# A change to a kernel

A Trainium2 kernel in raw Bass. Each change is traced through the code before it is run; then its result is given, and at the end why.

## The inputs

From the reference program:

~~~python
D_MODEL = 2048
BATCH = 1
SEQ = 256
DEPTH = 2
GRID_W = 64
HEAD_DIM = 128
A_HEADS = 8
A_KV_HEADS = 2
B_HEADS = 4
B_Q_LORA = 512
B_KV_LORA = 256
B_NOPE = 128
B_ROPE = 64
B_V = 128
C_HEADS = 4
WIN_ROWS = 8
WIN_COLS = 16
D_MIX = A_HEADS * HEAD_DIM + B_HEADS * B_V + C_HEADS * HEAD_DIM
Q_BLOCK = 128
ROPE_THETA = 10000.0
NORM_EPS = 1e-6
IN_SPLITS = (
    A_HEADS * HEAD_DIM,
    A_KV_HEADS * HEAD_DIM,
    A_KV_HEADS * HEAD_DIM,
    A_HEADS * HEAD_DIM,
    B_Q_LORA,
    B_KV_LORA,
    B_ROPE,
    B_HEADS * B_V,
    C_HEADS * HEAD_DIM,
    C_HEADS * HEAD_DIM,
    C_HEADS * HEAD_DIM,
    C_HEADS * HEAD_DIM,
)
D_IN = sum(IN_SPLITS)
DEPTH_2 = 1
MIX_WIDTH = D_MODEL
NSA_HEAD_DIM = 64
NSA_HEADS = (MIX_WIDTH // 2) // NSA_HEAD_DIM
NSA_KV_HEADS = max(1, NSA_HEADS // 4)
NSA_GROUP = NSA_HEADS // NSA_KV_HEADS
NSA_WIDTH = NSA_HEADS * NSA_HEAD_DIM
NSA_KV_WIDTH = NSA_KV_HEADS * NSA_HEAD_DIM
CMP_LEN = 32
CMP_STRIDE = 16
CMP_HIDDEN = 128
EPS = 1e-6
def setup_inputs(seed=0):
    out = dict(first_inputs(seed))
    for name, value in second_inputs(seed + 1).items():
        if name != "x":
            out[name + "_2"] = value
    return out
def setup_inputs(seed=0):
    import zlib
    import numpy as np
    out = dict(_drawn_inputs(seed))
    spreads = {}
    factors = {'b_q_norm': 2.673,
     'b_ada_2': 7.85,
     'g_norm_mix_2': 8.0,
     'g_norm_ffn_2': 26.553,
     'g_norm_final_2': 8.058,
     'cmp_pe_k_2': 8.0,
     'cmp_pe_v_2': 43.693,
     'cmp_k_w1_2': 3.299,
     'cmp_k_w2_2': 3.147,
     'g_nsa_out_2': 64.0,
     'g_ret_out_2': 8.0,
     'peer_u_2': 2.669}
    for name, (base, spread) in spreads.items():
        noise = np.random.default_rng([zlib.crc32(name.encode()), seed]).standard_normal(out[name].shape)
        drawn = base * np.exp(spread * noise) if base else spread * noise
        out[name] = __import__('jax').numpy.asarray(drawn.astype(out[name].dtype))
    for name, factor in factors.items():
        out[name] = (out[name] * factor).astype(out[name].dtype)
    return out
~~~

## The kernel

This version passes the check below. Parts that the changes do not touch are left out, as marked.

~~~python
from contextlib import ExitStack
import numpy as np
import concourse.bass as bass
from concourse import mybir
P = 128
F32 = mybir.dt.float32
F32R = mybir.dt.float32r
BF16 = mybir.dt.bfloat16
U32 = mybir.dt.uint32
ALU = mybir.AluOpType
ACT = mybir.ActivationFunctionType
AX = mybir.AxisListType.X
SEQ, DM = 256, 2048
T = SEQ // P
KD = DM // P
LAYERS = 2
HD = 128
# ... lines 18 to 20 left out
NSA_HEADS, NSA_D = 16, 64
CMP_LEN, CMP_STRIDE = 32, 16
NCMP = (SEQ - CMP_LEN) // CMP_STRIDE + 1
# ... lines 24 to 26 left out
MODS = 6
R = 4
UNIT = 2048
TM_G, FM_G, LAT_G, WO_G = 6, 6, 1, 4
LAYER_G = TM_G + FM_G + LAT_G + WO_G
TM2_G, FM2_G, CMP_G, WQ_G = 3, 10, 1, 4
G_TM2 = LAYERS * LAYER_G
G_FM2 = G_TM2 + TM2_G
G_CMP = G_FM2 + FM2_G
G_WO2 = G_CMP + CMP_G
G_WQ = G_WO2 + WO_G
G_EXP = G_WQ + WQ_G
PARTS = 4
PART = KEYS // PARTS
PART_G = PART // R
EXPERT_ORDER = ("U0", "U1", "V0", "U2", "V1", "U3", "V2", "V3")
G_OF = {name: G_EXP + i * PART_G for i, name in enumerate(EXPERT_ORDER)}
HALVED = "V2"
PASS_G = PART_G // 2
GROUPS = G_EXP + len(EXPERT_ORDER) * PART_G
BATCH = 8
# ... lines 48 to 50 left out
ADA_TM, ADA_FM, ADA_WO = 20, 20, 16
# ... lines 52 to 55 left out
A_WO2 = A_FM2 + ADA_FM2
assert A_WO2 + ADA_WO2 == ADA_UNITS
MOD_CUTS = (0, A_TM2 // 2, A_WO2 // 2, ADA_UNITS // 2)
A_Q, A_K, A_V, B_CQ, C_V, B_CKV, B_KR, TM_W = 0, 1024, 1280, 1536, 2048, 2560, 2816, 3072
# ... lines 60 to 100 left out
class Steps:
    def __init__(self, eng, sem):
        self.eng, self.sem, self.base, self.n = eng, sem, 0, 0
    def region(self, base):
        self.base, self.n = base, 0
    def __call__(self, ins):
        ins.then_inc(self.sem, 1)
# ... lines 108 to 114 stand in the diff
ACTS = WL + 2 * UNIT
GATE_PARTS = 3
TOKEN_COLS = 128
def block(nc, stream, ada, cond, small, const1, const2, decays, keys, nbr_bias, g_post, g_final, x, out):
# ... lines 119 to 121 left out
    def sem(name):
        return ctx.enter_context(nc.semaphore(name))
    with ctx:
        X = sb("X", [P, T, DM])
# ... lines 126 to 128 left out
        mod = sb("mod", [P, MODS * KD])
        mod_parts = sb("mod_parts", [P, ADA_UNITS])
        gsc = sb("gsc", [P, 2, KD])
        stat = sb("stat", [P, 384])
# ... lines 133 to 148 left out
        hh, hl = hhl[:, :, 0, :], hhl[:, :, 1, :]
        wh, wl = sb("wh", [P, 2, UNIT], F32R), sb("wl", [P, 2, UNIT], F32R)
        act_e = [sb("act0", [P, PART, SEQ]), sb("act1", [P, PART, SEQ])]
        ps = ctx.enter_context(nc.psum_tensor("ps", [P, 8, 512], F32))
        def area(at, *dims, buf=BIG):
            n = int(np.prod(dims))
            v = buf[:, at:at + n]
            if len(dims) == 1:
                return v
            names = "abcd"[:len(dims)]
            spec = "p (" + " ".join(names) + ") -> p " + " ".join(names)
            return v.rearrange(spec, **dict(zip(names, dims)))
# ... lines 161 to 166 left out
        Xn = area(ACTS, T, DM)
        hT = area(ACTS + 6144, KD, SEQ)
        Y = area(ACTS, T, DM)
        crow = area(256, 2, ADA_UNIT)
        PT = area(ACTS, T, TM_W)
        PF = area(ACTS + 6144, FM_C, SEQ)
        OT = PF[:, 0:KD, :]
# ... lines 174 to 186 left out
        gpost = area(ACTS + 6144 + KD * SEQ, DM)
        lsquares = area(ROT, T, 512)
# ... lines 189 to 199 left out
        OT2 = [PF2[:, NQ:NQ + 8, :], PF2[:, RG:RG + 8, :]]
# ... lines 201 to 238 left out
        ss2, rstd2 = stat[:, 0:2], stat[:, 2:4]
# ... lines 240 to 242 left out
        ms2 = stat[:, 140:142]
        gw = area(144, T, NGATE, buf=stat)
        cmx, crs = stat[:, 240:272], stat[:, 272:304]
# ... lines 246 to 251 stand in the diff
        a_ready = [sem(f"a_ready{s}") for s in range(2)]
        a_used = sem("a_used")
        loaded, cond_ready = sem("loaded"), sem("cond_ready")
# ... lines 255 to 265 stand in the diff
        qk_ready, tr_full, tr_done, lt_done = sem("qk_ready"), sem("tr_full"), sem("tr_done"), sem("lt_done")
        lat_done, qpe_ready, kpe_full, kpe_done = sem("lat_done"), sem("qpe_ready"), sem("kpe_full"), sem("kpe_done")
# ... lines 268 to 271 left out
        yrs_done = sem("yrs_done")
        pe_passed, pool_passed, dve_passed = sem("pe_passed"), sem("pool_passed"), sem("dve_passed")
# ... lines 274 to 284 left out
        g1_full = sem("g1_full")
# ... lines 286 to 289 left out
        hh_done, hl_done = sem("hh_done"), sem("hl_done")
        nh_done, nl_done = sem("nh_done"), sem("nl_done")
# ... lines 292 to 297 left out
        TM_N = TM_G + WO_G
        N_TM2 = LAYERS * TM_N
        N_WO2 = N_TM2 + TM2_G
        N_FM = LAYERS * FM_G * R
        N_WQ = N_FM + FM2_G * R
        N_U = N_WQ + WQ_G * R
# ... lines 304 to 306 left out
        def _(sp):
# ... lines 308 to 317 left out
            sp.wait_ge(unit_done, G_OF["V3"] * R)
            sp.dma_start(gfin, g_final).then_inc(gfin_ready, 16)
            for t in range(T):
                sp.wait_ge(fin_ready, t + 1)
                sp.dma_start(out[0, t * P:(t + 1) * P, :], X[:, t, :]).then_inc(out_done, 16)
            sp.wait_ge(out_done, 16 * T)
        @blk.tensor
        def _(pe):
# ... lines 326 to 328 left out
            def settle():
                pe.sem_inc(pe_passed, 1)
            def keep_awake(n, bank):
                for _ in range(n):
# ... lines 333 to 341 stand in the diff
                        for kk in range(4):
                            w, k = slice(kk * 512, kk * 512 + cols), 4 * s + kk
                            first, end = k == 0, k == KD - 1
                            o = ps[:, 2 * pair + t, 0:cols]
                            mm(o, hh[:, k, tok], wh[:, s % 2, w], start=first, stop=False)
# ... lines 347 to 356 stand in the diff
                    last = mm(ps[:, 4 + c, 0:SEQ], wl[:, c % 2, w], hh[:, k, :], start=False, stop=(k == KD - 1),
                              skip_group_check=True)
                last.then_inc(unit_done, 1)
            def up_narrow(g, c, n):
# ... lines 361 to 363 left out
                for k in range(KD):
                    w = slice(k * P, (k + 1) * P)
                    mm(o, wh[:, c % 2, w], hh[:, k, :], start=(k == 0), stop=False)
                    mm(o, wh[:, c % 2, w], hl[:, k, :], start=False, stop=False)
# ... lines 368 to 392 stand in the diff
                    for c in range(R):
                        up(l * LAYER_G + i + TM_G, c, l * FM_C + i * R + c)
# ... lines 395 to 411 left out
                def scores(j):
                    i, pair = j // 2, 2 * (j % 2)
# ... lines 414 to 476 left out
                for j in range(ROUNDS):
                    i, pair, buf = j // 2, 2 * (j % 2), j % 2
# ... lines 479 to 491 left out
                    for hh2 in range(2):
                        h = pair + hh2
                        for kt in range(T):
                            v = (PT[:, kt, A_V + i * HD:A_V + (i + 1) * HD] if i < 2 else
                                 vB[:, kt, h * HD:(h + 1) * HD] if i == 2 else
                                 PT[:, kt, C_V + h * HD:C_V + (h + 1) * HD])
                            last = mm(ps[:, 6 + buf, hh2 * SEQ:(hh2 + 1) * SEQ], v, probT[buf][:, hh2, kt, :],
                                      start=(kt == 0), stop=(kt == 1))
# ... lines 500 to 514 stand in the diff
                    last = mm(ps[:, 4, t * NGATE:(t + 1) * NGATE], hT[:, k, t * P:(t + 1) * P],
                              c2("w_gate", KD, NGATE)[:, k, :], start=(k == 0), stop=(k == KD - 1))
# ... lines 517 to 521 left out
            pe.wait_ge(fm_free, N_WQ + R)
            keep_awake(20, 0)
            for w in range(2):
                pe.wait_ge(cin_done, w + 1)
                for u in range(2):
# ... lines 527 to 530 left out
                    last.then_inc(unit_done, 1)
# ... lines 532 to 540 left out
            for t in range(T):
                for h in range(NSA_HEADS):
                    c, half = nsa_chunk(h)
# ... lines 544 to 617 left out
            for kind in range(2):
# ... lines 619 to 622 left out
                for c in range(8):
                    for t in range(T):
                        src = (onsa[:, t * NSA_HEADS + 2 * c:t * NSA_HEADS + 2 * c + 2, :].rearrange("p a b -> p (a b)")
# ... lines 626 to 631 left out
            def gate_row(j, bank):
                for k in range(KD):
                    last = mm(ps[:, bank + k // 4, (k % 4) * P:(k % 4 + 1) * P],
                              mod[:, j * KD + k:j * KD + k + 1].to_broadcast([P, P]), ident, start=True, stop=True)
                return last
# ... lines 637 to 647 stand in the diff
                for j in range(BATCH):
                    at = (j % 4) * TOKEN_COLS
                    last = mm(ps[:, bank + j // 4, at:at + GATE_PARTS * PART], hot1[:, b, j, :],
                              hot2[:, b, :, j, :], start=True, stop=True)
                last.then_inc(g_full, 1)
            def up_quarter(q):
                g0, n0 = G_OF[f"U{q}"], N_U + q * PART
# ... lines 655 to 674 left out
            def down_quarter(q):
# ... lines 676 to 679 left out
                g0 = G_OF[f"V{q}"]
# ... lines 681 to 687 left out
            def down_half_unit(g, c, p, first, last_unit):
# ... lines 689 to 698 left out
                last.then_inc(unit_done, 1)
            def down_halves(q):
                pe.wait_ge(g_used, (q + 1) * PART)
                pe.wait_ge(fm_free, N_U + PARTS * PART + R)
                for p in range(2):
                    g0, n0 = G_OF[HALVED] + p * PASS_G, (q + 1) * PART + p * PASS_G * R
# ... lines 705 to 707 left out
                    def slots(i, first, end):
                        for c in range(R):
                            batch(i * R + (n0 + c), c % 2, 4 * (c % 2) + 2 * (1 - p))
                            down_half_unit(i + g0, c, p, first and c == 0, end and c == R - 1)
                    slots(0, True, False)
# ... lines 713 to 722 stand in the diff
                for j in range(16):
                    last = mm(ps[:, 4 * t + j // 4, (j % 4) * P:(j % 4 + 1) * P], qP[:, j, t * P:(t + 1) * P],
# ... lines 725 to 743 left out
        @blk.scalar
        def _(act):
# ... lines 746 to 767 stand in the diff
                    act.wait_ge(unit_done, g * R + (c - 1))
                return f(blocks(wh[:, c % 2, :], cols), blocks(ring[:, c, :], cols), ACT.Copy)
            def next_high(g, c, free=False, cols=512):
                high(g + (c + 1) // R, (c + 1) % R, free, cols).then_inc(hi_done, 1)
            def rows_slots(dst, g, col, pair, free=False, cols=512, after=512):
                for c in range(R):
                    next_high(g, c, free and c == 0, cols if c < R - 1 else after)
                rows_out(dst, g, col, pair, cols)
            def rows_out(dst, g, col, pair, cols=512):
                act.wait_ge(unit_done, g * R + R)
                f(dst[:, :, bass.ds(col, cols)], ps[:, 2 * pair:2 * pair + 2, 0:cols], ACT.Copy).then_inc(tm_free, 1)
            def up_out(dst, g, c, chunk, func):
                act.wait_ge(unit_done, g * R + (c + 1))
# ... lines 781 to 786 left out
            def half_out(dst, g, c, chunk):
                act.wait_ge(unit_done, g * R + (c + 1))
                f(dst[:, chunk, :], ps[:, 4 + c, SEQ:2 * SEQ], ACT.Copy).then_inc(half_done, 1)
            def shape(dst, n, chunk, func):
                act.wait_ge(fm_free, n + (R + 1))
                act.sem_inc(act_passed, 1)
# ... lines 793 to 796 left out
            f(crow, crow, ACT.Silu).then_inc(c_ready, 1)
            with act.Fori(0, LAYERS) as l:
# ... lines 799 to 812 stand in the diff
                for j in range(FM_C - 1):
                    next_high(l * LAYER_G + (TM_G + j // R), j % R)
# ... lines 815 to 820 left out
                for b in range(0, 5, 2):
                    act.wait_ge(tr_full, 8 * l + (b + 1))
                    f(qkT[:, 2 * b:2 * b + 2, :], ps[:, b, :], ACT.Copy).then_inc(tr_done, 1)
                def exps(j):
                    i, buf = j // 2, j % 2
                    act.wait_ge(nb_done, ROUNDS * l + (j + 1))
                    scale = {0: HD ** -0.5, 1: HD ** -0.5, 2: (HD + 64) ** -0.5, 3: 1.0}[i]
                    for h in range(2):
                        for t in range(T):
                            o = prob[buf][:, h, t, :]
                            src = o if i == 3 else ps[:, 2 * buf + h, t * SEQ:(t + 1) * SEQ]
                            last = f(o, src, ACT.Exp, scale=scale, bias=nb[:, buf, 2 * h + t:2 * h + t + 1],
                                     accum_out=rs[:, buf, 2 * h + t:2 * h + t + 1])
# ... lines 834 to 837 left out
                act.wait_ge(unit_done, gl * R + 1)
                f(qnT, ps[:, 4:6, :], ACT.Copy).then_inc(lat_done, 1)
                act.wait_ge(unit_done, gl * R + 3)
                f(knT, ps[:, 4:6, :], ACT.Copy).then_inc(lat_done, 1)
                act.wait_ge(unit_done, gl * R + 4)
                f(vB, ps[:, 6:8, :], ACT.Copy).then_inc(lat_done, 1)
                act.sem_inc(hi_done, R)
                for j in range(ROUNDS):
                    act.wait_ge(t_full, ROUNDS * l + (j + 1))
                    f(probT[j % 2], ps[:, 4:6, :], ACT.Copy).then_inc(pt_done, 1)
                    if j < ROUNDS - 2:
                        exps(j + 2)
# ... lines 850 to 870 stand in the diff
            f(gw, ps[:, 4, 0:T * NGATE], ACT.Sigmoid).then_inc(gw_done, 1)
# ... lines 872 to 896 left out
            def nexps(i):
                act.wait_ge(n_nb, i + 1)
                for t in range(T):
                    for r in range(4):
                        p = nprob[i % 2][:, r, 0:P] if t == 0 else nprob[i % 2][:, r, P:3 * P]
                        j = 4 * t + r
                        last = f(p, p, ACT.Exp, scale=NSA_D ** -0.5, bias=nb[:, i % 2, j:j + 1],
                                 accum_out=rs[:, i % 2, j:j + 1])
# ... lines 905 to 907 left out
            for i in range(8):
                act.wait_ge(n_t, i + 1)
                f(nprobT[:, 0:2, :], ps[:, 4:6, 0:3 * P], ACT.Copy).then_inc(n_pt, 1)
                if i < 6:
                    nexps(i + 2)
            for i in range(2):
                act.wait_ge(n_pv, 8 + i + 1)
                src = ps[:, 4:6, :].rearrange("p b (r t e) -> p t (b r) e", r=2, t=T)
# ... lines 916 to 918 left out
            for c in range(8):
                act.wait_ge(ot_full, c // 2 + 1)
                f(OT2[0][:, c, :], ps[:, c // 2, (c % 2) * SEQ:(c % 2 + 1) * SEQ], ACT.Copy,
                  scale=c2("g_nsa")[:, c:c + 1]).then_inc(ot_done, 1)
# ... lines 923 to 935 stand in the diff
                f(stage_h[:, c % 2, :], act_e[q % 2][:, chunk, :], ACT.Copy).then_inc(hi_done, 1)
            def high_pair(g, c, chunk):
                high(g, c)
                f(pairs[c % 2][:, 0, :, :], act_e[0][:, bass.ds(chunk, 2), :], ACT.Copy).then_inc(hi_done, 1)
            def down_halves(q):
                for p in range(2):
                    g0 = G_OF[HALVED] + p * PASS_G
# ... lines 943 to 949 left out
                    else:
                        high(G_OF["V3"], 0)
                        act.wait_ge(g_used, PARTS * PART)
                        f(stage_h[:, 0, :], act_e[1][:, 0, :], ACT.Copy).then_inc(hi_done, 1)
# ... lines 954 to 959 left out
            def up_quarter(q):
                g0, dst = G_OF[f"U{q}"], act_e[q % 2]
# ... lines 962 to 1011 left out
            def down_quarter(q):
                g0 = G_OF[f"V{q}"]
# ... lines 1014 to 1036 left out
            act.wait_ge(unit_done, GROUPS * R)
            f(ysum[1][:, 0, :], ps[:, 0:4, :], ACT.Copy).then_inc(y_used, 1)
            act.wait_ge(x_done, T * (LAYERS + 3 + PARTS))
            for t in range(T):
                f(squares[:, t, :], X[:, t, :], ACT.Square, accum_out=ss2[:, t:t + 1]).then_inc(fss_done, 1)
        @blk.gpsimd
        def _(pool):
            steps = Steps(pool, pool_step)
            pl = nc.gpsimd
            def rsqrt(parts, mean, out_ap, signal):
                pool.sem_inc(pool_passed, 1)
                for o, src, n in parts:
                    steps(pl.tensor_scalar(o, src, 1.0 / n, EPS, ALU.mult, ALU.add))
# ... lines 1050 to 1056 stand in the diff
                    for h in range(2):
                        pool.wait_ge(a_used, (first + i) * 2 + (h + 1))
                        pool.sem_inc(pool_passed, 1)
                        pool.dma_start(aring[:, h, :], ada[first + i, h]).then_inc(a_ready[h], 16)
            pool.dma_start(area(C1, CONST1_W), const1).then_inc(c1_ready, 16)
            pool.wait_ge(loaded, 32)
            with pool.Fori(0, LAYERS) as l:
# ... lines 1064 to 1070 left out
                pool.wait_ge(unit_done, l * (LAYER_G * R) + (TM_G + FM_G) * R)
                pool.sem_inc(pool_passed, 1)
# ... lines 1073 to 1076 left out
                pl.tensor_tensor(nb8, nb8, c1("nbr")[:, None, :].to_broadcast([P, 8, SEQ]), ALU.add).then_inc(bias_masked, 1)
                pool.wait_ge(o_done, ROUNDS * (l + 1))
                pool.sem_inc(pool_passed, 1)
                pool.dma_start(gpost, g_post[l]).then_inc(gpost_ready, 16)
# ... lines 1081 to 1091 stand in the diff
            pool.dma_start(area(C2, CONST2_W), const2).then_inc(c2_ready, 16)
            pl.memset(kcz, 0.0).then_inc(zeroed, 1)
            rstd_of(LAYERS, sq_done, prs_done)
            modulation(A_TM2 // 2, ADA_TM2 + ADA_FM2)
            pool.wait_ge(unit_done, G_CMP * R)
            for w in range(2):
                pl.memset(cmp_in[w], 0.0).then_inc(zeroed, 1)
            pl.memset(kz, 0.0).then_inc(zeroed, 1)
# ... lines 1100 to 1102 left out
            pool.wait_ge(nss_done, 1)
            rsqrt([(hs, hs, NSA_D)], hs, cw, nrs_done)
# ... lines 1105 to 1111 stand in the diff
            rsqrt([(ms2, ss2, DM)], ms2, rstd2, frs_done)
        @blk.vector
        def _(dve):
            v = nc.vector
            st = Steps(dve, dve_step)
# ... lines 1117 to 1140 stand in the diff
                return tt(blocks(wl[:, c % 2, :], cols), blocks(ring[:, c, :], cols), blocks(wh[:, c % 2, :].bitcast(F32), cols),
                          ALU.subtract)
            def next_low(g, c, cols=512):
                low(g + (c + 1) // R, (c + 1) % R, cols).then_inc(lo_done, 1)
            def column_sum(dst, n, c, chunk):
                dve.wait_ge(half_done, n + 1)
                tt(dst[:, chunk, :], dst[:, chunk, :], ps[:, 4 + c, 0:SEQ], ALU.add).then_inc(fm_free, 1)
            def modulation(first, j):
                h = j % 2
                dve.wait_ge(a_ready[h], first * 16 + 16 * (j // 2 + 1))
                w = aring[:, h, :]
                stt(w, w, 1.0, crow[:, h, :], ALU.mult, ALU.mult,
                    accum_out=mod_parts[:, bass.ds(first * 2 + j, 1)]).then_inc(a_used, 1)
            def take_modulation(part):
                first, end = MOD_CUTS[part], MOD_CUTS[part + 1]
                cols = slice(first, end)
                pair = mod_parts[:, 2 * first:2 * end].rearrange("p (a b) -> p a b", b=2)
# ... lines 1158 to 1160 left out
                tt(mod[:, cols], mod[:, cols], small_of("b_ada")[:, cols], ALU.add).then_inc(mod_done, 1)
# ... lines 1162 to 1175 left out
            dve.wait_ge(loaded, 32)
            dve.sem_inc(tm_free, 2)
# ... lines 1178 to 1183 stand in the diff
                st.region(l * DVE_STEPS)
                st(v.tensor_copy(gcol, g_pre[:, l, :]))
# ... lines 1186 to 1189 left out
                for b in range(8):
                    dve.wait_ge(nh_done, l * 8 + (b + 1))
                    for k in (2 * b, 2 * b + 1):
# ... lines 1193 to 1205 stand in the diff
                        modulation(l_ada + (TM_G // 2 - 1) * R, j)
                def squares_of(t):
# ... lines 1208 to 1267 left out
                def maxima(j):
# ... lines 1269 to 1272 left out
                    scale = {0: HD ** -0.5, 1: HD ** -0.5, 2: (HD + 64) ** -0.5, 3: 1.0}[i]
                    if i == 3:
# ... lines 1275 to 1279 left out
                        src = prob[buf].rearrange("p h t k -> p (h t) k")
# ... lines 1281 to 1307 left out
                dve.wait_ge(unit_done, gl * R + R)
                dve.sem_inc(lo_done, R)
                dve.wait_ge(shaped, (l + 1) * GATE_CHUNKS)
                for j in range(ROUNDS):
                    if j < ROUNDS - 1:
                        normalise(j + 1)
                    else:
                        low(gl + LAT_G, 0).then_inc(lo_done, 1)
                    if j < ROUNDS - 2:
                        maxima(j + 2)
                    dve.wait_ge(pv_full, ROUNDS * l + (j + 1))
                    heads = slice(2 * j, 2 * j + 2)
# ... lines 1320 to 1336 stand in the diff
            take_modulation(0)
            dve.wait_ge(mod_done, 1)
            def scales(a, j):
# ... lines 1340 to 1348 stand in the diff
                    for h in (2 * c, 2 * c + 1):
                        modulation(i * R + A_TM2 // 2, h)
# ... lines 1351 to 1363 left out
            dve.wait_ge(fm_free, N_WQ + R)
            pe_cols = c2("pe", 2, CMP_LEN)
            for w, chunk in ((0, KC), (1, VC)):
                dve.wait_ge(zeroed, w + 2)
                for half in range(2):
                    rows = slice(half * 64, half * 64 + 64)
                    for gp in range(2):
                        for a in range(2):
                            src = PF2[rows, chunk + gp, :].rearrange("p (n b) -> p b n", b=16)[:, :, a:a + NCMP]
# ... lines 1373 to 1477 left out
            v.tensor_reduce(hs[:, 0:16], sq16, AX, ALU.add).then_inc(nss_done, 1)
            dve.wait_ge(nrs_done, 2)
            tt(yret, yret, cw[:, 0:16].unsqueeze(2).to_broadcast([P, 16, HD]), ALU.mult).then_inc(n_normed, 1)
            dve.wait_ge(shaped, LAYERS * GATE_CHUNKS + 8)
            for c in range(8):
                dve.wait_ge(ot_full, 4 + c // 2 + 1)
                stt(OT2[1][:, c, :], ps[:, 4 + c // 2, (c % 2) * SEQ:(c % 2 + 1) * SEQ], c2("g_ret")[:, c:c + 1],
# ... lines 1485 to 1514 stand in the diff
                    column_sum(qP, N_WQ + j - 1, (j - 1) % R, j - 1)
            column_sum(qP, N_WQ + WQ_G * R - 1, R - 1, WQ_G * R - 1)
# ... lines 1517 to 1608 left out
            def halves(row):
                return row.rearrange("p t (a two) -> p t a two", two=2)
# ... lines 1611 to 1833 left out
    half = n // 2
# ... lines 1835 to 1909 left out
~~~

## The check

Each version is built for the chip and then run in the instruction-level simulator with its race detector on. The run must end, and the outputs must be finite and agree with the reference within bounds. A version can fail by a data race, a semaphore race, a deadlock, NaN or inf, wrong values, a read of memory that it has not written, or a refusal by the build. The simulator fills memory that was never written with NaN and refuses most reads of bytes that still belong to an earlier tile. The race detector takes semaphore waits and drains, with what follows from them, as order. Queue order serves between TensorE's matmuls and transposes, except in the row-tile case below; on another engine it does not order a compute instruction's write after an earlier compute instruction's read, whatever the distance. It also counts as data races, when nothing orders them, two engines on one PSUM bank and 32-partition quadrant, reads included; two matmuls from different row tiles of one tiling mode into one bank and quadrant; and two Pool instructions in which different Q7 cores both read or both write the same 16 partitions, the cores being counted from each operand's start partition. A wait on an engine's compute instruction covers its earlier compute instructions. Most reads of SBUF or PSUM bytes last written under another tensor's name are refused, padding included.

## Change 1, to the kernel above

~~~diff
--- before.py
+++ after.py
@@ -108,7 +108,7 @@
         self.n += 1
     def done(self):
         self.eng.wait_ge(self.sem, self.base + self.n)
-DVE_STEPS, POOL_STEPS = 60, 7
+DVE_STEPS, POOL_STEPS = 58, 8
 HH = 4672
 WH = HH + 2 * KD * SEQ
 WL = WH + 2 * UNIT
@@ -246,6 +246,8 @@
         cw = stat[:, 304:336]
         hs = stat[:, 336:368]
         ypart, yhalf = area(368, T, WO_G, buf=stat), area(376, T, 2, buf=stat)
+        xs = stat[:, 380:382]
+        grow = area(ACTS + 6144 + KD * SEQ, DM)
         gcol, glat = gsc[:, 0, :], gsc[:, 1, 0:6]
         w_ready = [sem(f"w_ready{s}") for s in range(R)]
         unit_done = sem("unit_done")
@@ -255,11 +257,12 @@
         c1_ready, bias_ready, gpost_ready = sem("c1_ready"), sem("bias_ready"), sem("gpost_ready")
         bias_masked = sem("bias_masked")
         c_ready = sem("c_ready")
-        x_done = sem("x_done")
+        x_done, x_half, xg_done, grow_done = sem("x_done"), sem("x_half"), sem("xg_done"), sem("grow_done")
+        ysq_done, ylast_sq, yg_done = sem("ysq_done"), sem("ylast_sq"), sem("yg_done")
         tm_free, fm_free = sem("tm_free"), sem("fm_free")
         half_done, shaped, act_passed = sem("half_done"), sem("shaped"), sem("act_passed")
         sq_done, prs_done, xn_done = sem("sq_done"), sem("prs_done"), sem("xn_done")
-        ht_full, ht_done = sem("ht_full"), sem("ht_done")
+        ht_full, ht_act, ht_dve = sem("ht_full"), sem("ht_act"), sem("ht_dve")
         mod_sum, mod_done = sem("mod_sum"), sem("mod_done")
         dve_step, pool_step = sem("dve_step"), sem("pool_step")
         qss_done, qrs_done = sem("qss_done"), sem("qrs_done")
@@ -333,9 +336,19 @@
                     mm(ps[:, bank, 0:P], ident, ident, start=True, stop=True)
             def split(g, c):
                 pe.wait_ge(lo_done, g * R + (c + 1))
-            def rows_group(g, n, pair, cols=512):
+            def operand_part(use, part):
+                pe.wait_ge(hl_done, use * 4 + (part + 1))
+                settle()
+            def norm_part(l, part):
+                pe.wait_ge(nl_done, l * 8 + 2 * (part + 1))
+                settle()
+            def rows_group(g, n, pair, cols=512, use=None, layer=None):
                 pe.wait_ge(tm_free, n + 1)
                 for s in range(R):
+                    if use is not None:
+                        operand_part(use, s)
+                    if layer is not None:
+                        norm_part(layer, s)
                     split(g, s)
                     for t in range(T):
                         tok = slice(t * P, (t + 1) * P)
@@ -347,10 +360,12 @@
                             mm(o, hh[:, k, tok], wl[:, s % 2, w], start=False, stop=False)
                             last = mm(o, hl[:, k, tok], wh[:, s % 2, w], start=False, stop=end)
                     last.then_inc(unit_done, 1)
-            def up(g, c, n):
+            def up(g, c, n, use=None):
                 pe.wait_ge(fm_free, n + 1)
                 split(g, c)
                 for k in range(KD):
+                    if use is not None and k % 4 == 0:
+                        operand_part(use, k // 4)
                     w = slice(k * P, (k + 1) * P)
                     mm(ps[:, 4 + c, :], wh[:, c % 2, w], hhl[:, k, :, :].rearrange("p a b -> p (a b)"), start=(k == 0), stop=False,
                        skip_group_check=True)
@@ -368,25 +383,20 @@
                     last = mm(o, wl[:, c % 2, w], hh[:, k, :], start=False, stop=(k == KD - 1))
                 last.then_inc(unit_done, 1)
             def prenorm(i):
-                pe.wait_ge(xn_done, T * (i + 1))
                 for b in range(8):
+                    if b % 2 == 0:
+                        pe.wait_ge(xn_done, i * 8 + (b + 2))
                     for kk in range(2):
                         k = 2 * b + kk
                         for t in range(T):
                             last = pe.transpose(ps[:, b, kk * SEQ + t * P:kk * SEQ + (t + 1) * P],
                                                 Xn[:, t, k * P:(k + 1) * P], ident)
                     last.then_inc(ht_full, 1)
-            def operand(use):
-                pe.wait_ge(hl_done, use * 2 + 2)
-                settle()
             pe.wait_ge(loaded, 32)
             with pe.Fori(0, LAYERS) as l:
                 prenorm(l)
-                pe.wait_ge(nl_done, l * 8 + 8)
-                settle()
-                with pe.Fori(0, TM_G // 2 - 1) as i:
-                    for p in range(2):
-                        rows_group(l * LAYER_G + i * 2 + p, l * TM_N + i * 2 + p, p)
+                for i in range(TM_G - 2):
+                    rows_group(l * LAYER_G + i, l * TM_N + i, i % 2, layer=None if i else l)
                 for p, cols in ((0, 512), (1, TM_END)):
                     rows_group(l * LAYER_G + (TM_G - 2 + p), l * TM_N + (TM_G - 2 + p), p, cols)
                 with pe.Fori(0, FM_G) as i:
@@ -500,15 +510,12 @@
                     last.then_inc(pv_full, 1)
                 keep_awake(14, 4)
                 pe.wait_ge(o_done, ROUNDS * (l + 1))
-                operand(l)
-                with pe.Fori(0, WO_G // 2) as i:
-                    for p in range(2):
-                        rows_group(l * LAYER_G + i * 2 + (TM_G + FM_G + LAT_G + p), l * TM_N + i * 2 + (TM_G + p), p)
-                keep_awake(64, 7)
+                for i in range(WO_G):
+                    rows_group(l * LAYER_G + (TM_G + FM_G + LAT_G + i), l * TM_N + (TM_G + i), i % 2, use=None if i else l)
+                keep_awake(40, 7)
             prenorm(LAYERS)
-            operand(LAYERS)
             for i in range(TM2_G):
-                rows_group(G_TM2 + i, N_TM2 + i, i % 2)
+                rows_group(G_TM2 + i, N_TM2 + i, i % 2, use=None if i else LAYERS)
             pe.wait_ge(c2_ready, 16)
             for t in range(T):
                 for k in range(KD):
@@ -637,11 +644,10 @@
             pe.wait_ge(mod_done, 2)
             gate_row(2, 4).then_inc(g1_full, 1)
             keep_awake(9, 0)
-            operand(LAYERS + 1)
             for i in range(WO_G):
-                rows_group(G_WO2 + i, N_WO2 + i, i % 2)
+                rows_group(G_WO2 + i, N_WO2 + i, i % 2, use=None if i else LAYERS + 1)
             pe.wait_ge(tm_free, N_WO2 + WO_G + 1)
-            keep_awake(54, 0)
+            keep_awake(24, 0)
             prenorm(LAYERS + 1)
             def batch(n, b, bank):
                 pe.wait_ge(hot_done, n + 1)
@@ -713,10 +719,8 @@
                     with pe.Fori(1, PASS_G - 1) as i:
                         slots(i, False, False)
                     slots(PASS_G - 1, False, True)
-            operand(LAYERS + 2)
-            with pe.Fori(0, WQ_G) as i:
-                for c in range(R):
-                    up(i + G_WQ, c, i * R + (N_WQ + c))
+            for j in range(WQ_G * R):
+                up(G_WQ + j // R, j % R, N_WQ + j, use=None if j else LAYERS + 2)
             pe.wait_ge(fm_free, N_U + R)
             pe.wait_ge(keys_ready, 16)
             for t in range(T):
@@ -746,22 +750,28 @@
             def f(o, i, func, **kw):
                 return nc.scalar.activation(o, i, func, **kw)
             def square_sums(i):
-                for t in range(T):
-                    act.wait_ge(x_done, T * i + (t + 1))
-                    f(Xn[:, t, :], X[:, t, :], ACT.Square, accum_out=ss2[:, t:t + 1]).then_inc(sq_done, 1)
-            def prenorm(i, scale, shift):
-                square_sums(i)
-                for b in range(1, 8, 2):
+                act.wait_ge(x_done, T * i + 1)
+                f(Xn[:, 0, :], X[:, 0, :], ACT.Square, accum_out=ss2[:, 0:1]).then_inc(sq_done, 1)
+                for half in range(2):
+                    act.wait_ge(x_half if half == 0 else x_done, i + 1 if half == 0 else T * i + 2)
+                    cols = slice(half * (DM // 2), (half + 1) * (DM // 2))
+                    f(Xn[:, 1, cols], X[:, 1, cols], ACT.Square, accum_out=xs[:, half:half + 1]).then_inc(sq_done, 1)
+            def prenorm(i, use, scale, shift):
+                for part in range(4):
+                    b = 2 * part + 1
                     act.wait_ge(ht_full, 8 * i + (b + 1))
                     for kk in range(2):
                         k = 2 * b + kk
                         f(hT[:, k, :], ps[:, b, kk * SEQ:(kk + 1) * SEQ], ACT.Identity, scale=scale(k),
-                          bias=shift(k)).then_inc(ht_done, 1)
-            def halves(src):
-                return [src[:, 0:8, :], src[:, 8:16, :]]
+                          bias=shift(k)).then_inc(ht_act, 1)
+                    act.wait_ge(ht_act, KD * (use - LAYERS) // 4 + 2 * (part + 1))
+                    act.wait_ge(ht_dve, KD * (use - LAYERS) // 4 + 2 * (part + 1))
+                    f(hh[:, 4 * part:4 * part + 4, :], hT[:, 4 * part:4 * part + 4, :], ACT.Copy).then_inc(hh_done, 1)
+            def quarters(src):
+                return [src[:, 4 * part:4 * part + 4, :] for part in range(4)]
             def high_operand(parts):
-                for half in range(2):
-                    f(hh[:, half * 8:half * 8 + 8, :], parts[half], ACT.Copy).then_inc(hh_done, 1)
+                for part in range(4):
+                    f(hh[:, 4 * part:4 * part + 4, :], parts[part], ACT.Copy).then_inc(hh_done, 1)
             def high(g, c, free=False, cols=512):
                 act.wait_ge(w_ready[c], 16 * (g + 1))
                 if not free:
@@ -799,14 +809,16 @@
                 square_sums(l)
                 for b in range(8):
                     act.wait_ge(ht_full, l * 8 + (b + 1))
+                    if b == 4:
+                        next_high(l * LAYER_G, 0, True)
                     for k in (2 * b, 2 * b + 1):
                         ins = f(hh[:, k, :], ps[:, b, (k % 2) * SEQ:(k % 2 + 1) * SEQ], ACT.Copy, scale=gcol[:, k:k + 1])
                     ins.then_inc(nh_done, 1)
-                for p in range(2):
-                    rows_slots(PT, l * LAYER_G + p, p * 512, p, free=p == 0)
-                with act.Fori(1, TM_G // 2 - 1) as i:
-                    for p in range(2):
-                        rows_slots(PT, l * LAYER_G + i * 2 + p, i * 1024 + p * 512, p)
+                for c in range(1, R):
+                    next_high(l * LAYER_G, c)
+                rows_out(PT, l * LAYER_G, 0, 0)
+                for i in range(1, TM_G - 2):
+                    rows_slots(PT, l * LAYER_G + i, i * 512, i % 2)
                 g = l * LAYER_G + (TM_G - 2)
                 rows_slots(PT, g, (TM_G - 2) * 512, 0, after=TM_END)
                 rows_slots(PT, g + 1, (TM_G - 1) * 512, 1, cols=TM_END)
@@ -850,21 +862,26 @@
                 gw0 = l * LAYER_G + (TM_G + FM_G + LAT_G)
                 high(gw0, 0).then_inc(hi_done, 1)
                 act.wait_ge(o_done, ROUNDS * (l + 1))
-                high_operand(halves(OT))
+                high_operand(quarters(OT))
                 for i in range(WO_G):
                     g = l * LAYER_G + (TM_G + FM_G + LAT_G + i)
                     for c in range(R):
                         next_high(g, c)
-                    act.wait_ge(unit_done, g * R + R)
-                    pair = ps[:, 2 * (i % 2):2 * (i % 2) + 2, :]
-                    f(Y[:, :, i * 512:(i + 1) * 512], pair, ACT.Copy)
-                    for t in range(T):
-                        last = f(lsquares[:, t, 0:512], pair[:, t, :], ACT.Square, accum_out=ypart[:, t, i:i + 1])
-                    last.then_inc(tm_free, 1)
+                        if i and c < T:
+                            act.wait_ge(tm_free, l * TM_N + (TM_G + i + 2))
+                            f(lsquares[:, c, 0:512], Y[:, c, (i - 1) * 512:i * 512], ACT.Square,
+                              accum_out=ypart[:, c, i - 1:i]).then_inc(ysq_done, 1)
+                    if i < WO_G - 1:
+                        rows_out(Y, g, i * 512, i % 2)
+                act.wait_ge(unit_done, g * R + R)
+                for t in range(T):
+                    if t:
+                        act.wait_ge(yg_done, 5 * l + 4)
+                    f(lsquares[:, t, 0:512], ps[:, 2 + t, :], ACT.Square,
+                      accum_out=ypart[:, t, WO_G - 1:WO_G]).then_inc(tm_free if t else ylast_sq, 1)
+            square_sums(LAYERS)
             act.wait_ge(gsc_done, 1)
-            prenorm(LAYERS, lambda k: gsc[:, 0, k:k + 1], lambda k: mod[:, k:k + 1])
-            act.wait_ge(ht_done, KD)
-            high_operand(halves(hT))
+            prenorm(LAYERS, LAYERS, lambda k: gsc[:, 0, k:k + 1], lambda k: mod[:, k:k + 1])
             for i in range(TM2_G):
                 rows_slots(PT2, G_TM2 + i, i * 512, i % 2)
             act.wait_ge(gates_full, 1)
@@ -923,13 +940,27 @@
             act.wait_ge(n_normed, 2)
             high(G_WO2, 0).then_inc(hi_done, 1)
             act.wait_ge(ot_done, 16)
-            high_operand(OT2)
+            high_operand([OT2[0][:, 0:4, :], OT2[0][:, 4:8, :], OT2[1][:, 0:4, :], OT2[1][:, 4:8, :]])
             for i in range(WO_G):
-                rows_slots(Y, G_WO2 + i, i * 512, i % 2)
+                for c in range(R):
+                    next_high(G_WO2 + i, c)
+                    if i == 0 and c == 0:
+                        act.wait_ge(g1_full, 1)
+                        act.wait_ge(hl_done, (LAYERS + 2) * 4)
+                        f(grow.rearrange("p (a b) -> p a b", a=4), ps[:, 4:8, :], ACT.Copy).then_inc(grow_done, 1)
+                    if i and c >= R - T:
+                        t = c - (R - T)
+                        act.wait_ge(xg_done, i)
+                        f(lsquares[:, t, 0:512], X[:, t, (i - 1) * 512:i * 512], ACT.Square,
+                          accum_out=ypart[:, t, i - 1:i]).then_inc(sq_done, 1)
+                if i < WO_G - 1:
+                    rows_out(Y, G_WO2 + i, i * 512, i % 2)
+            act.wait_ge(x_done, T * (LAYERS + 2))
+            for t in range(T):
+                f(Xn[:, t, (WO_G - 1) * 512:DM], X[:, t, (WO_G - 1) * 512:DM], ACT.Square,
+                  accum_out=ypart[:, t, WO_G - 1:WO_G]).then_inc(sq_done, 1)
             act.wait_ge(gsc_done, 2)
-            prenorm(LAYERS + 1, lambda k: gsc[:, 1, k:k + 1], lambda k: mod[:, 3 * KD + k:3 * KD + k + 1])
-            act.wait_ge(ht_done, KD * 2)
-            high_operand(halves(hT))
+            prenorm(LAYERS + 1, LAYERS + 2, lambda k: gsc[:, 1, k:k + 1], lambda k: mod[:, 3 * KD + k:3 * KD + k + 1])
             def high_v(g, c, q):
                 high(g, c)
                 chunk = (g - G_OF[f"V{q}"]) * R + c
@@ -1050,7 +1081,16 @@
                 steps.done()
                 pl.tensor_tensor(out_ap, mean, power[:, 0:mean.shape[-1]], ALU.pow).then_inc(signal, 1)
             def rstd_of(i, wait_sem, signal):
-                pool.wait_ge(wait_sem, T * (i + 1))
+                pool.wait_ge(wait_sem, 3 * (i + 1))
+                pool.sem_inc(pool_passed, 1)
+                steps(pl.tensor_tensor(ss2[:, 1:2], xs[:, 0:1], xs[:, 1:2], ALU.add))
+                steps.done()
+                rsqrt([(ms2, ss2, DM)], ms2, rstd2, signal)
+            def group_squares(signal):
+                steps(pl.tensor_tensor(yhalf, ypart[:, :, 0:2], ypart[:, :, 2:4], ALU.add))
+                steps.done()
+                steps(pl.tensor_tensor(ss2, yhalf[:, :, 0], yhalf[:, :, 1], ALU.add))
+                steps.done()
                 rsqrt([(ms2, ss2, DM)], ms2, rstd2, signal)
             def modulation(first, n):
                 with pool.Fori(0, n // 2) as i:
@@ -1081,11 +1121,7 @@
                 modulation(l * (ADA_LAYER // 2) + (ADA_TM + ADA_FM) // 2, ADA_WO)
                 pool.wait_ge(tm_free, l * TM_N + (TM_N + 2))
                 pool.sem_inc(pool_passed, 1)
-                steps(pl.tensor_tensor(yhalf, ypart[:, :, 0:2], ypart[:, :, 2:4], ALU.add))
-                steps.done()
-                steps(pl.tensor_tensor(ss2, yhalf[:, :, 0], yhalf[:, :, 1], ALU.add))
-                steps.done()
-                rsqrt([(ms2, ss2, DM)], ms2, rstd2, yrs_done)
+                group_squares(yrs_done)
                 assert steps.n == POOL_STEPS, steps.n
             steps.region(LAYERS * POOL_STEPS)
             pool.wait_ge(x_done, T * (LAYERS + 1))
@@ -1105,7 +1141,9 @@
             pool.wait_ge(nss_done, 2)
             rsqrt([(hs[:, 0:16], hs[:, 0:16], HD)], hs[:, 0:16], cw[:, 0:16], nrs_done)
             modulation(A_WO2 // 2, ADA_WO2)
-            rstd_of(LAYERS + 1, sq_done, prs_done)
+            pool.wait_ge(sq_done, 3 * (LAYERS + 1) + T * WO_G)
+            pool.sem_inc(pool_passed, 1)
+            group_squares(prs_done)
             pool.wait_ge(a_used, ADA_UNITS + 2)
             pool.dma_start(side, keys).then_inc(keys_ready, 16)
             pool.wait_ge(fss_done, T)
@@ -1117,24 +1155,37 @@
             tt, ts, stt = v.tensor_tensor, v.tensor_scalar, v.scalar_tensor_tensor
             def normed(i):
                 dve.wait_ge(prs_done, i + 1)
-                for t in range(T):
-                    ts(Xn[:, t, :], X[:, t, :], rstd2[:, t:t + 1], None, ALU.mult).then_inc(xn_done, 1)
-            def prenorm(i, scale, shift):
+                for block in range(4):
+                    cols = slice(block * 512, (block + 1) * 512)
+                    for t in range(T):
+                        ts(Xn[:, t, cols], X[:, t, cols], rstd2[:, t:t + 1], None, ALU.mult).then_inc(xn_done, 1)
+            def prenorm(i, use, scale, shift):
                 normed(i)
-                for b in range(0, 8, 2):
+                def shifted(part):
+                    b = 2 * part
                     dve.wait_ge(ht_full, 8 * i + (b + 1))
                     for kk in range(2):
                         k = 2 * b + kk
                         o, src = hT[:, k, :], ps[:, b, kk * SEQ:(kk + 1) * SEQ]
-                        ts(o, src, scale(k), shift(k), ALU.mult, ALU.add).then_inc(ht_done, 1)
-            def halves(src):
-                return [src[:, 0:8, :], src[:, 8:16, :]]
+                        ts(o, src, scale(k), shift(k), ALU.mult, ALU.add).then_inc(ht_dve, 1)
+                parts = quarters(hT)
+                shifted(0)
+                for part in range(4):
+                    if part < 3:
+                        shifted(part + 1)
+                    low_part(parts[part], use, part)
+                dve.wait_ge(hl_done, use * 4 + 4)
+                dve.sem_inc(dve_passed, 1)
+            def quarters(src):
+                return [src[:, 4 * part:4 * part + 4, :] for part in range(4)]
+            def low_part(src, use, part):
+                k = slice(4 * part, 4 * part + 4)
+                dve.wait_ge(hh_done, use * 4 + (part + 1))
+                tt(hl[:, k, :], src, hh[:, k, :].bitcast(F32), ALU.subtract).then_inc(hl_done, 1)
             def low_operand(parts, use):
-                for half in range(2):
-                    k = slice(half * 8, half * 8 + 8)
-                    dve.wait_ge(hh_done, use * 2 + (half + 1))
-                    tt(hl[:, k, :], parts[half], hh[:, k, :].bitcast(F32), ALU.subtract).then_inc(hl_done, 1)
-                dve.wait_ge(hl_done, use * 2 + 2)
+                for part in range(4):
+                    low_part(parts[part], use, part)
+                dve.wait_ge(hl_done, use * 4 + 4)
                 dve.sem_inc(dve_passed, 1)
             def low(g, c, cols=512):
                 dve.wait_ge(hi_done, g * R + (c + 1))
@@ -1178,6 +1229,7 @@
             dve.sem_inc(fm_free, 4)
             dve.sem_inc(a_used, 2)
             dve.sem_inc(x_done, 2)
+            dve.sem_inc(x_half, 1)
             dve.wait_ge(c_ready, 1)
             dve.wait_ge(c1_ready, 16)
             with dve.Fori(0, LAYERS) as l:
@@ -1193,13 +1245,15 @@
                         ins = stt(hl[:, k, :], ps[:, b, (k % 2) * SEQ:(k % 2 + 1) * SEQ], gcol[:, k:k + 1],
                                   hh[:, k, :].bitcast(F32), ALU.mult, ALU.subtract)
                     ins.then_inc(nl_done, 1)
+                    if b == 3:
+                        next_low(l * LAYER_G, 0)
                 dve.wait_ge(nl_done, l * 8 + 8)
                 dve.sem_inc(dve_passed, 1)
                 l_ada = l * (ADA_LAYER // 2)
-                with dve.Fori(0, TM_G // 2 - 1) as i:
-                    for j in range(2 * R):
-                        next_low(l * LAYER_G + i * 2 + j // R, j % R)
-                        modulation(l_ada + i * R, j)
+                for j in range((TM_G - 2) * R):
+                    if j:
+                        next_low(l * LAYER_G + j // R, j % R)
+                    modulation(l_ada, j)
                 for j in range(2 * R):
                     next_low(l * LAYER_G + (TM_G - 2 + j // R), j % R, TM_END if R - 1 <= j < 2 * R - 1 else 512)
                     if j < R:
@@ -1320,17 +1374,32 @@
                     tt(OT[:, heads, :].rearrange("p h k -> p (h k)"), ps[:, 6 + j % 2, :],
                        PF[:, heads, :].rearrange("p h k -> p (h k)"), ALU.mult).then_inc(o_done, 1)
                 dve.wait_ge(o_done, ROUNDS * (l + 1))
-                low_operand(halves(OT), l)
-                with dve.Fori(0, WO_G // 2) as i:
-                    for j in range(2 * R):
-                        next_low(l * LAYER_G + i * 2 + (TM_G + FM_G + LAT_G + j // R), j % R)
-                        modulation(l_ada + i * R + (ADA_TM + ADA_FM) // 2, j)
+                low_operand(quarters(OT), l)
+                g0 = l * LAYER_G + (TM_G + FM_G + LAT_G)
+                def columns(group):
+                    return slice(group * 512, (group + 1) * 512)
+                for j in range(WO_G * R):
+                    next_low(g0 + j // R, j % R)
+                    modulation(l_ada + (ADA_TM + ADA_FM) // 2, j)
+                    i, c = j // R, j % R
+                    if i and c == R - 2:
+                        if i == 1:
+                            dve.wait_ge(gpost_ready, 16 * l + 16)
+                        dve.wait_ge(ysq_done, 2 * (3 * l + i))
+                        w = columns(i - 1)
+                        tt(Y[:, :, w], Y[:, :, w], gpost[:, w].unsqueeze(1).to_broadcast([P, T, 512]), ALU.mult).then_inc(yg_done, 1)
+                w = columns(WO_G - 1)
+                dve.wait_ge(unit_done, (g0 + WO_G) * R)
+                tt(Y[:, 1, w], ps[:, 3, :], gpost[:, w], ALU.mult).then_inc(yg_done, 1)
+                dve.wait_ge(ylast_sq, l + 1)
+                tt(Y[:, 0, w], ps[:, 2, :], gpost[:, w], ALU.mult).then_inc(yg_done, 1)
                 dve.wait_ge(yrs_done, l + 1)
-                dve.wait_ge(gpost_ready, 16 * l + 16)
-                for t in range(T):
-                    st(stt(Y[:, t, :], Y[:, t, :], rstd2[:, t:t + 1], gpost, ALU.mult, ALU.mult))
-                    st.done()
-                    tt(X[:, t, :], X[:, t, :], Y[:, t, :], ALU.add).then_inc(x_done, 1)
+                dve.wait_ge(yg_done, 5 * l + 5)
+                dve.sem_inc(dve_passed, 1)
+                stt(X[:, 0, :], Y[:, 0, :], rstd2[:, 0:1], X[:, 0, :], ALU.mult, ALU.add).then_inc(x_done, 1)
+                for half in range(2):
+                    w = slice(half * (DM // 2), (half + 1) * (DM // 2))
+                    stt(X[:, 1, w], Y[:, 1, w], rstd2[:, 1:2], X[:, 1, w], ALU.mult, ALU.add).then_inc(x_done if half else x_half, 1)
                 dve.wait_ge(x_done, T * l + 2 * T)
                 assert st.n == DVE_STEPS, st.n
             st.region(LAYERS * DVE_STEPS)
@@ -1340,9 +1409,7 @@
                 stt(gsc[:, a, :], mod[:, j * KD:(j + 1) * KD], 1.0, g_pre[:, LAYERS + a, :], ALU.add, ALU.mult).then_inc(gsc_done, 1)
                 dve.wait_ge(gsc_done, a + 1)
             scales(0, 1)
-            prenorm(LAYERS, lambda k: gsc[:, 0, k:k + 1], lambda k: mod[:, k:k + 1])
-            dve.wait_ge(ht_done, KD)
-            low_operand(halves(hT), LAYERS)
+            prenorm(LAYERS, LAYERS, lambda k: gsc[:, 0, k:k + 1], lambda k: mod[:, k:k + 1])
             with dve.Fori(0, TM2_G) as i:
                 for c in range(R):
                     next_low(i + G_TM2, c)
@@ -1485,30 +1552,34 @@
                     PF2[:, RG + c, :], ALU.mult, ALU.mult).then_inc(ot_done, 1)
             low(G_WO2, 0).then_inc(lo_done, 1)
             dve.wait_ge(ot_done, 16)
-            low_operand(OT2, LAYERS + 1)
-            with dve.Fori(0, WO_G // 2) as i:
-                for j in range(2 * R):
-                    next_low(i * 2 + (G_WO2 + j // R), j % R)
-                    modulation(i * R + A_WO2 // 2, j)
+            low_operand([OT2[0][:, 0:4, :], OT2[0][:, 4:8, :], OT2[1][:, 0:4, :], OT2[1][:, 4:8, :]], LAYERS + 1)
+            for j in range(WO_G * R):
+                next_low(G_WO2 + j // R, j % R)
+                modulation(A_WO2 // 2, j)
+                i, c = j // R, j % R
+                if i and c == 1:
+                    w = slice((i - 1) * 512, i * 512)
+                    dve.wait_ge(tm_free, N_WO2 + i + 2)
+                    dve.wait_ge(grow_done, 1)
+                    st(tt(Y[:, :, w], Y[:, :, w], grow[:, w].unsqueeze(1).to_broadcast([P, T, 512]), ALU.mult))
+                    st.done()
+                    tt(X[:, :, w], X[:, :, w], Y[:, :, w], ALU.add).then_inc(xg_done, 1)
+            w = slice((WO_G - 1) * 512, DM)
+            dve.wait_ge(unit_done, (G_WO2 + WO_G) * R)
+            for t in range(T):
+                st(tt(Y[:, t, w], ps[:, 2 + t, :], grow[:, w], ALU.mult))
+            st.done()
+            tt(X[:, :, w], X[:, :, w], Y[:, :, w], ALU.add).then_inc(x_done, T)
             take_modulation(2)
             dve.wait_ge(mod_done, 3)
             scales(1, 4)
-            dve.wait_ge(tm_free, N_WO2 + WO_G + 2)
-            dve.wait_ge(g1_full, 1)
-            row = ps[:, 4:8, :].rearrange("p a b -> p (a b)")
-            for t in range(T):
-                st(tt(Y[:, t, :], Y[:, t, :], row, ALU.mult))
-                st.done()
-                tt(X[:, t, :], X[:, t, :], Y[:, t, :], ALU.add).then_inc(x_done, 1)
             dve.wait_ge(x_done, T * (LAYERS + 2))
-            prenorm(LAYERS + 1, lambda k: gsc[:, 1, k:k + 1], lambda k: mod[:, 3 * KD + k:3 * KD + k + 1])
+            prenorm(LAYERS + 1, LAYERS + 2, lambda k: gsc[:, 1, k:k + 1], lambda k: mod[:, 3 * KD + k:3 * KD + k + 1])
             def low_v(g, c, q):
                 low(g, c)
                 chunk = (g - G_OF[f"V{q}"]) * R + c
                 tt(stage_l[:, c % 2, :], act_e[q % 2][:, chunk, :], stage_h[:, c % 2, :].bitcast(F32),
                    ALU.subtract).then_inc(lo_done, 1)
-            dve.wait_ge(ht_done, KD * 2)
-            low_operand(halves(hT), LAYERS + 2)
             for j in range(WQ_G * R):
                 next_low(G_WQ + j // R, j % R)
                 if j:
~~~

### Trace

1. Hunks in order.
   - `DVE_STEPS` goes 60→58 and `POOL_STEPS` 7→8.
   - `xs` takes stat 380:382. `grow` takes BIG at ACTS+6144+KD*SEQ.
   - New semaphores are `x_half`, `xg_done`, `grow_done`, `ysq_done`, `ylast_sq`, `yg_done`, and `ht_done` is split into `ht_act`/`ht_dve`.
   - PE: `operand_part` and `norm_part` replace whole-operand waits in `rows_group` and `up`. `prenorm` waits `xn_done` by column block. Loops over groups are unrolled.
   - ACT: `square_sums` splits token tile 1 in halves. `prenorm` makes hh in quarters. Slot 1's high part is hoisted into the layer prenorm. The Y squares are delayed by a group.
   - ACT in the second model: `grow` is copied out of banks 4-7, with squares by column group.
   - Pool: `rstd_of` adds the xs halves, and `group_squares` is factored out.
   - DVE: quarter-wise norm and low parts, column-group Y*gpost and X updates.

2. Step constants. The DVE layer loses two `st(stt(...))`, so 60−2=58. Pool `rstd_of` gains one step, so 7+1=8. Both agree. stat: ypart is 368..375, yhalf 376..379, xs 380..381, inside 384 with no overlap.

3. Layer prenorm. `xn_done` gets 4 blocks × 2 = 8. PE at b=0 waits i*8+2, at b=6 i*8+8, and block b/2 holds chunks 2b..2b+3, so the columns match. Can PE group 0 overwrite a prenorm bank still being read? It writes banks 0 and 1 after `norm_part(l, 0)`, that is nl_done ≥ 8l+2. DVE's stt on banks 0 and 1 gave those counts, each after ACT's nh_done. Groups on banks 2 and 3 start after s=3 has waited 8l+8. These banks are free.

4. Hoisted slot 1: ACT at b=4 does `next_high(l * LAYER_G, 0, True)` once ht_full ≥ 8l+5. PE's earlier matmuls on wh[:,1] precede those transposes. DVE after b=3 waits hi_done g*R+2, which ACT gives without needing DVE. There is no cycle, and `if j:` skips the repeated low, so lo_done counts stay right.

5. Layer output. ACT squares of group i−1 wait tm_free 10l+6+i+2, which is the initial 2 plus that group's `rows_out`. ysq_done is 6 per layer, and DVE waits 2*(3l+i): 2, 4, 6 in layer 0. yg_done is 3+1+1=5 per layer. Last group: ACT reads bank 2 while DVE reads bank 3; ACT takes bank 3 only after yg_done 5l+4, and DVE takes bank 2 only after ylast_sq l+1. No two engines meet on a bank. tm_free gains 6+3+1=10=TM_N, which Pool's TM_N+2 wait needs.

6. X update: x_done gains 2 per layer and x_half 1, with initial values 2 and 1. ACT's waits T*i+1, i+1 and T*i+2 match. Each scratch write into Xn (the bytes of Y) follows the stt that read that part of Y. xs is read by Pool after sq_done 3(i+1), and rewritten only after prs_done has led to the next X. These are ordered.

7. Second model, first prenorm (use=LAYERS=2). DVE reads even banks 0, 2, 4, 6 and ACT odd banks 1, 3, 5, 7, one of each per part. The ht waits are 16*0//4+2(part+1). PE's group 0 with use=2 writes `ps[:, 2 * pair + t]`, banks 0 and 1, after hl_done ≥ 9. hl part 0 follows hh part 0, which waited ht_act and ht_dve ≥ 2, so banks 0 and 1 were evacuated. This closes because the first group's banks are exactly part 0's.

8. WO2 stage. hl_done for use 3 ends at 16=(LAYERS+2)*4, so `grow` is written after DVE's OT2 reads, and ACT's own reads sit behind hh_done. PE writes banks 4-7 next in `prenorm(LAYERS + 1)`, behind DVE's use of grow. tm_free totals 2+23+3=28, and PE waits N_WO2+WO_G+1=23+5=28, satisfied without group 3. sq_done is 9+6+2=17=3*3+8. x_done goes 6+2=8=T*(LAYERS+2). Regions such as ROT are left out and not judged.

9. Second prenorm (use=LAYERS+2=4), followed on PE by
   `up(G_WQ + j // R, j % R, N_WQ + j, use=None if j else LAYERS + 2)`.
   The same question as in step 7: which bank does the first unit write, and who still reads it? j=0 gives c=0, and `up` writes `ps[:, 4 + c, :]`, bank 4, all 512 columns, with `start=(k == 0)`. Its waits before k=0 are three.
   - `fm_free` ≥ N_WQ+1: PE earlier passed `pe.wait_ge(fm_free, N_WQ + R)`, so already met.
   - `split(G_WQ, 0)`, lo_done ≥ G_WQ*R+1: G_WO2+WO_G=G_WQ, and the WO2 loop's j=15 `next_low(G_WO2+3, 3)` makes exactly that slot before prenorm begins.
   - `operand_part(4, 0)`: hl_done ≥ 17, that is part 0 alone.

10. DVE order in `prenorm`: shifted(0) reads bank 0, shifted(1) bank 2, `low_part(..., 0)` gives hl_done 17, then shifted(2) reads `ps[:, 4, 0:512]`, chunks k=8 and 9. That read is issued after the very increment that releases PE. hl_done 17 therefore covers banks 0 and 2 on DVE, and not bank 4. Does something else hold PE? Its next wait, `operand_part(4, 1)`, comes at k=4, after four rounds of matmuls have already written bank 4. The printed parts between `prenorm(LAYERS + 1)` and this loop are function definitions. The removed line `operand(LAYERS + 2)` had waited for all of hl, and so for every bank.

11. Consequence: PE's write and DVE's read of bank 4, the same columns and all quadrants, are unordered. The Trainium skill's PSUM page states that TensorE writing and VectorE reading one bank and quadrant at once is a collision the hardware does not arbitrate. Even apart in time, the start matmul would replace transposes not yet read. Units c=1..3 on banks 5-7 follow all four parts, so only bank 4 is exposed.

12. Weighing: the layers and the TM2 and WO2 uses close; in the layers' prenorm and the TM2 use the first group lands on part 0's banks 0 and 1. The query projection starts on bank 4, part 2's bank, with a wait for part 0 only. Bad values could follow as well, but the missing order exists on every schedule and the race detector meets it first. The forecast is a data race on PSUM bank 4 between PE's first `up` and DVE's `shifted(2)`.

Verdict before the run: it fails with a data race (chance of passing: 4 in 100).

### Result

The version failed with a data race.

~~~text
PsumBankConflict: PSUM bank conflict (core 0): PE WRITE(ps) and the earlier DVE READ(ps) both use PSUM bank 4, partitions 0-31, and nothing orders them: the earlier instruction is DVE instruction #946 and engine PE is only synchronized with DVE instructions through #944.
Prior Instruction I-12006 : DVE TensorScalarPtr out=[dt.float32@BIG_set+29504:[[37440, 128], [1, 256]]] in=[dt.float32@ps_set+2304:[[4096, 128], [1, 256]], dt.float32@gsc_set+25:[[32, 128], [1, 1]], dt.float32@mod_set+57:[[96, 128], [1, 1]]] op0=AluOpType.mult reverse0=False op1=AluOpType.add reverse1=False apply_transpose=False is_tensor_scalar_addr=False is_scalar_tensor_tensor=False is_tensor_tensor_scan=False negate_second_output=False  update:S[ht_dve]++1
Current Instruction I-3644 :  PE Matmult out=[dt.float32@ps_set+2048:[[4096, 128], [1, 512]]] in=[dt.float32r@hhl_set:[[8192, 128], [1, 512]], dt.float32r@wh_set:[[4096, 128], [1, 128]]] start_tensor_calc=True stop_tensor_calc=False tile_size=(128, 128) tile_position=(0, 0) 
~~~

## Trying a fix

Step 10 found it. `ps_set+2304` is bank 4 from column 256, chunk 9 of `shifted(2)`, DVE #946; #944 is `low_part` 0, all that PE awaited. `low_part` 1 follows both bank 4 reads, so PE needs that count before its first query unit.

~~~diff
--- before.py
+++ after.py
@@ -720,4 +720,5 @@
                         slots(i, False, False)
                     slots(PASS_G - 1, False, True)
+            operand_part(LAYERS + 2, 1)
             for j in range(WQ_G * R):
                 up(G_WQ + j // R, j % R, N_WQ + j, use=None if j else LAYERS + 2)
~~~

The added wait asks for `hl_done` 18, which DVE gives after both reads of bank 4; ACT reads only odd banks there. Banks 5 to 7 come after all four parts. DVE and ACT reach part 1 without any query unit, so no cycle arises. Only `pe_passed` gains a count, and no printed line waits on it. The risk left is a later fault in the left-out regions or in the final values, which this stop hid. Chance of passing: 85 in 100.

The patched version passed the check.

The run confirms that waiting for part 1 orders both bank 4 reads before the first query unit, and that nothing it hid fails the check; it was not run on a chip. The patch cures the fault and keeps the quartered operand. It gives up the overlap of that unit's part 0 matmuls with `low_part` 1. `ht_dve` ≥ 14 would order the bank reads alone, but no run tested it.

## Why change 1 failed

The deciding rule, from the check and the Trainium skill's PSUM page, is that two engines on one PSUM bank and quadrant must be ordered. The removed `operand(LAYERS + 2)` kept it by waiting for both halves of hl, after every bank read. A chip could be harmed too: by that page if the two accesses overlap, and as step 11 says if the start matmul overwrites transposes before they are read (not run there).

The trace in hindsight. Steps 9 and 10 decided it: PE needs only the part 0 count, and DVE gives that count before it reads bank 4. Recounts agree: G_WO2+WO_G=G_WQ; tm_free is 2+23+3=28; sq_done is 9+6+2=17. Step 7 separates the safe use, whose first group writes part 0's banks. Step 8 left regions such as ROT unjudged because their lines are left out. The patched version keeps the rest of the change as it was, so its pass settles those regions for the simulator only.

To carry over. When a wait for a whole operand is split into parts, list which PSUM banks each consumer writes and check that its waits before the first write to a bank, on the part's signal or on another one, cover every earlier access to that bank by another engine, not only the operand data.
